# A change to a kernel

A Trainium2 kernel in Tile. Each change is traced through the code before it is run; then its result is given, and at the end why.

## The inputs

From the reference program:

~~~python
D_MODEL = 1024
BATCH = 1
SEQ = 512
DEPTH = 2
CTX_LEN = 256
GRID_W = 64
N_DIR = 2
MIX_W = 512
N_BRANCH = 3
HG_HEADS = 4
HG_DK = 128
HG_DV = MIX_W // HG_HEADS
ML_HEADS = 4
ML_DV = MIX_W // ML_HEADS
ML_DQK = ML_DV // 2
LRU_W = MIX_W
LRU_BLOCKS = 8
LRU_BD = LRU_W // LRU_BLOCKS
LRU_C = 8.0
CONV_W = 4
CONV_LEFT = 2
FFN_HIDDEN = ((8 * D_MODEL // 3 + 255) // 256) * 256
CHUNK = 64
EPS = 1e-6
NEG_BIG = -1e30
LB_TINY = 1e-30
IN_SIZES = (
    HG_HEADS * HG_DK,
    HG_HEADS * HG_DV,
    HG_HEADS * HG_DV,
    N_DIR * HG_HEADS * HG_DK,
    ML_HEADS * ML_DQK,
    ML_HEADS * ML_DQK,
    ML_HEADS * ML_DV,
    ML_HEADS * ML_DV,
    N_DIR * ML_HEADS,
    N_DIR * ML_HEADS,
    LRU_W,
    LRU_W,
    N_BRANCH * D_MODEL,
)
N_IN = sum(IN_SIZES)
ML_FGATE_IDX = 9
N_MIX_PARTS = 12
kernel_name = 'hybrid_hgrn2_mlstm_rglru_dit_trunk'
~~~

The reference program's inputs, by name, type and shape:

~~~text
x: float32 [1, 512, 1024]
c: float32 [1, 1024]
ctx: float32 [1, 256, 1024]
c_ctx: float32 [1024]
w_ada: float32 [2, 1024, 6144]
b_ada: float32 [2, 6144]
ln1: float32 [2, 1024]
w_in: float32 [2, 1024, 8208]
b_in: float32 [2, 8208]
hg_lb_raw: float32 [2, 2, 512]
hg_norm: float32 [2, 512]
ml_norm: float32 [2, 512]
conv_w: float32 [2, 4, 512]
conv_b: float32 [2, 512]
lru_gate_w: float32 [2, 2, 2, 8, 64, 64]
lru_gate_b: float32 [2, 2, 2, 512]
lru_lambda: float32 [2, 2, 512]
w_branch: float32 [2, 3, 512, 1024]
w_out: float32 [2, 1024, 1024]
ln2: float32 [2, 1024]
w_ffn_in: float32 [2, 1024, 5632]
w_ffn_out: float32 [2, 2816, 1024]
final_norm: float32 [1024]
~~~

## The kernel

This version passes the check below. Parts that the changes do not touch are left out, as marked.

~~~python
from contextlib import ExitStack
from itertools import chain
import concourse.bass as bass
import concourse.tile as tile
from concourse import mybir
from concourse._compat import with_exitstack
F32 = mybir.dt.float32
F32R = mybir.dt.float32r
I32 = mybir.dt.int32
U8 = mybir.dt.uint8
AF = mybir.ActivationFunctionType
OP = mybir.AluOpType
AX = mybir.AxisListType
D = 1024
NK = 8
CTX = 256
LAT = 512
T = CTX + LAT
NCH = 6
GW = 64
GR = 8
FFN = 2816
HID_PARTS = ((0, 8), (8, 8), (16, 6))
EPS = 1e-6
LRU_C = 8.0
GELU_C = 0.7978845608028654
O_Q, O_V, O_G, O_F = 0, 512, 1024, 1536
O_MQ, O_MK, O_MV, O_MO = 2560, 2816, 3072, 3584
O_IG, O_LX, O_LY, O_GATE = 4096, 4112, 4624, 5136
ORD = ((0, 1, 2, 3, 4, 5), (1, 0, 5, 4, 3, 2))
LEVELS = (1, 2, 4, 8, 16, 32, 64)
BUFS = {
    "q": 2, "F": 4, "K": 4, "Q": 3, "ks": 3, "kt": 2, "sd": 2, "o": 2, "th": 2, "z": 1, "v": 6,
    "bh": 8, "hid": 16, "gt": 2, "ny": 4, "tok": 6, "aw": 11, "jk": 1, "zs": 4, "adar": 2, "lt": 2, "xn": 8,
}
M_ORDER = (("v", 516), ("z", T), ("o", T), ("kt", T), ("ks", 384), ("F", T), ("sd", T), ("th", T), ("q", T), ("K", T), ("Q", T))
HOIST = 4000
@with_exitstack
def trunk_kernel(ctx: ExitStack, tc: tile.TileContext, a: dict, out: bass.AP):
    nc = tc.nc
    PSUM = bass.MemoryType.PSUM
    const = ctx.enter_context(tc.tile_pool(name="const", bufs=1))
    hp = ctx.enter_context(tc.tile_pool(name="hp", bufs=16))
    wp = ctx.enter_context(tc.tile_pool(name="wp", bufs=2))
    sm = ctx.enter_context(tc.tile_pool(name="sm", bufs=4))
    pp = ctx.enter_context(tc.tile_pool(name="pp", bufs=4, space=PSUM))
    dr = ctx.enter_context(tc.tile_pool(name="dr", bufs=1, space=bass.MemoryType.DRAM))
    n_names = [0]
    hoist = [0]
    part = [""]
    def nm(p):
        n_names[0] += 1
        return f"{part[0]}{p}{n_names[0]}"
    pool = [None]
    def S(tag, n=T, dt=F32, p=128):
        return pool[0].tile([p, n], dt, tag=tag, name=nm(tag), bufs=BUFS[tag])
    def phase(name, order=()):
        st = ExitStack()
        pool[0] = st.enter_context(tc.tile_pool(name=name, bufs=1, reuse_waits="tile"))
        for tag, n in order:
            S(tag, n)
        return st
    def H():
        return hp.tile([128, T], F32R, tag="h", name=nm("h"))
    def small(n, tag, p=128, dt=F32, bufs=4):
        return sm.tile([p, n], dt, tag=tag, name=nm(tag), bufs=bufs)
    def acc(dt=F32):
        return pp.tile([128, 512], dt, tag="acc", name=nm("acc"))
    def mx(dt=F32):
        return pp.tile([128, 512], dt, tag="mx", name=nm("mx"), bufs=2)
    def pl(dt=F32):
        return pp.tile([128, 512], dt, tag="pl", name=nm("pl"), bufs=2)
    def dram(shape):
        n = nm("d")
        return dr.tile(shape, F32, tag=n, name=n)
    def raw(ap, off, dims):
        return bass.AP(tensor=ap.tensor, offset=ap.offset + off, ap=[ap.ap[0]] + [list(d) for d in dims])
    V, ACT, G, PE = nc.vector, nc.scalar, nc.gpsimd, nc.tensor
    def ld(o, i):
        nc.sync.dma_start(o, i)
    ii = const.tile([128, 128], I32, name="ii")
    jj = const.tile([128, 128], I32, name="jj")
    G.iota(ii, pattern=[[0, 128]], base=0, channel_multiplier=1)
    G.iota(jj, pattern=[[1, 128]], base=0, channel_multiplier=0)
    ident = const.tile([128, 128], F32, name="ident")
    V.tensor_tensor(ident, ii, jj, op=OP.is_equal)
    ones = const.tile([128, 1], F32, name="ones")
    V.memset(ones, 1.0)
    crow = const.tile([16, 128], F32, name="crow")
    ld(crow[0:8], a["c"].rearrange("b (k p) -> (b k) p", p=128))
# ... lines 91 to 93 left out
    def tok_load(j0, j1):
        for j in range(j0, j1):
            t = S("tok", D)
            ld(t, a["ctx"][0, j * 128:(j + 1) * 128] if j < 2 else a["x"][0, (j - 2) * 128:(j - 1) * 128])
            tokst.append(t)
    def ada_src(l, s, j):
        return a["w_ada"][l][s * 256:(s + 1) * 256, j * 512:(j + 1) * 512].rearrange("(k p) c -> p k c", p=128)
    def aw_load(j):
        awt[j] = []
        for s in range(4):
            w = S("aw", 1024).rearrange("p (k c) -> p k c", k=2)
            ld(w, ada_src(0, s, j))
            awt[j].append(w)
    def rows(ap):
        return ap.rearrange("(r p) -> r p", p=128)
    vec = [{}, {}]
    negb, halfb = [None, None], [None, None]
    vtiles = []
    for l in range(2):
        specs = [
            [("b_ada", rows(a["b_ada"][l]), 48), ("ln1", rows(a["ln1"][l]), 8)],
            [("ln2", rows(a["ln2"][l]), 8), ("conv_w", a["conv_w"][l].rearrange("j (t p) -> (j t) p", p=128), 16),
             ("conv_b", rows(a["conv_b"][l]), 4),
# ... lines 117 to 123 left out
        for i, sp_ in enumerate(specs):
            n = sum(s[2] for s in sp_)
            vt_ = const.tile([128, n], F32, name=f"vec{l}{i}")
            vtiles.append((sp_, vt_, n))
            r = 0
            for name, src, k in sp_:
                vec[l][name] = vt_[:, r:r + k]
                r += k
    def vec_dma(i):
        sp_, vt_, n = vtiles[i]
        st = small(128, "vst", bufs=2)
        r = 0
        for name, src, k in sp_:
            ld(st[r:r + k], src)
            r += k
        return st
    def vec_load(i, st=None):
        _, vt_, n = vtiles[i]
        st = st or vec_dma(i)
        ps = pl()
        PE.transpose(ps[:, :n], st[:n], ident[:n, :n])
        V.tensor_copy(vt_, ps[:, :n])
    ps = pl()
    PE.transpose(ps[:, :16], crow, ident[:16, :16])
    csb = const.tile([128, 16], F32, name="csb")
    V.tensor_copy(csb, ps[:, :16])
    csg = const.tile([128, 16], F32, name="csg")
    ACT.activation(csg, csb, AF.Sigmoid)
    V.tensor_tensor(csg, csg, csb, op=OP.mult)
    csk = const.tile([128, 8, 2], F32, name="csk")
# ... lines 154 to 160 left out
    extra = [const.tile([128, T], F32, name=f"extra{i}") for i in range(2)]
    mod = [const.tile([128, 48, 2], F32, name=f"mod{l}") for l in range(2)]
    def split_w(w, n, wh, wl):
        ACT.activation(wh[:, :n], w[:, :n], AF.Copy)
        V.tensor_tensor(wl[:, :n], w[:, :n], wh[:, :n].bitcast(F32), op=OP.subtract)
    WN = 1088
    def wtiles():
        w = wp.tile([128, WN], F32, tag="w", name=nm("w"), bufs=2)
        wh = wp.tile([128, WN], F32R, tag="wh", name=nm("wh"), bufs=3)
        wl = wp.tile([128, WN], F32R, tag="wl", name=nm("wl"), bufs=3)
        return w, wh, wl
    def wload(src, r0, nk, c0, ncol, extra=None):
        with tc.high_priority(hoist[0]):
            w, wh, wl = wtiles()
            cw = ncol + (extra[1] if extra else 0)
            n = nk * cw
            v = w[:, :n].rearrange("p (k c) -> p k c", k=nk)
            ld(v[:, :, :ncol], src[r0:r0 + nk * 128, c0:c0 + ncol].rearrange("(k p) c -> p k c", p=128))
            if extra:
                ld(v[:, :, ncol:], src[r0:r0 + nk * 128, extra[0]:extra[0] + extra[1]].rearrange("(k p) c -> p k c", p=128))
            split_w(w, n, wh, wl)
        return (wh[:, :n].rearrange("p (k c) -> p k c", k=nk), wl[:, :n].rearrange("p (k c) -> p k c", k=nk))
    def ada_bias(l, j, p2):
        b = vec[l]["b_ada"][:, 4 * j:4 * j + 4]
        V.tensor_tensor(mod[l][:, 4 * j:4 * j + 4, :], p2, b[:, :, None].to_broadcast([128, 4, 2]), op=OP.add)
    def ada_pe(j):
        ps = pl()
        for s in range(4):
            w = awt[j][s]
            for k in range(2):
                kk = 2 * s + k
                PE.matmul(ps[0:2, :], csk[:, kk, :], w[:, k, :], start=kk == 0, stop=kk == 7)
        with tc.high_priority(HOIST):
            rw = S("adar", 512, p=2)
            V.tensor_copy(rw, ps[0:2, :])
            p2 = pl()
            for i in range(4):
                PE.transpose(p2[:, 2 * i:2 * i + 2], rw[:, i * 128:(i + 1) * 128], ident[0:2, 0:2])
            ada_bias(0, j, p2[:, 0:8].rearrange("p (i s) -> p i s", s=2))
    def ada_acc(ac, kk, wv):
        for i in range(2):
            if kk == 0:
                V.tensor_scalar(ac[i], wv, csk[:, kk, i:i + 1], None, op0=OP.mult)
            else:
                V.scalar_tensor_tensor(ac[i], wv, csk[:, kk, i:i + 1], ac[i], op0=OP.mult, op1=OP.add)
    def ada_reduce(l, j, ac):
        p2 = pl()
        for i in range(4):
            for k in range(2):
                PE.matmul(p2[:, 2 * i + k:2 * i + k + 1], ac[k][:, i * 128:(i + 1) * 128], ones, start=True, stop=True)
        ada_bias(l, j, p2[:, 0:8].rearrange("p (i s) -> p i s", s=2))
    def ada_steps(l, js):
        for j in js:
            ac = None
            for s in range(4):
                was, part[0] = part[0], f"ada{l}_{j}_"
                w = wp.tile([128, WN], F32, tag="w", name=nm("w"), bufs=2)
                wv = w[:, :1024].rearrange("p (k c) -> p k c", k=2)
                with tc.high_priority(HOIST):
                    ld(wv, ada_src(l, s, j))
                if s == 0:
                    ac = [S("ny", 512), S("ny", 512)]
                for k in range(2):
                    ada_acc(ac, 2 * s + k, wv[:, k, :])
                if s == 3:
                    ada_reduce(l, j, ac)
                part[0] = was
                yield
    nsc = [[const.tile([128, 8, 2], F32, name=f"nsc{l}{i}") for i in range(2)] for l in range(2)]
    def norm_scale(l, i, m0, m1):
        part = (1, 4)[i]
        lnv = vec[l][("ln1", "ln2")[i]]
        V.scalar_tensor_tensor(nsc[l][i][:, m0:m1], mod[l][:, part * 8 + m0:part * 8 + m1, :], 1.0,
                               lnv[:, m0:m1, None].to_broadcast([128, m1 - m0, 2]), op0=OP.add, op1=OP.mult)
    def rsqrt(o, x, shape, scale, eps, tag):
        n = 1
        for k in shape:
            n *= k
        def small(_, tg, dt=F32):
            t = sm.tile([128, n], dt, tag=tg, name=nm(tg))
            return t.rearrange("p (h c) -> p h c", h=shape[0]) if len(shape) > 1 else t
        h = small(n, tag + "h")
        V.tensor_scalar(h, x, scale, eps, op0=OP.mult, op1=OP.add)
        ti = small(n, tag + "i", dt=I32)
        V.tensor_scalar(ti, h.bitcast(I32), 1, None, op0=OP.logical_shift_right)
        V.tensor_scalar(ti, ti, -1, 0x5F3759DF, op0=OP.mult, op1=OP.add)
        y = ti.bitcast(F32)
        for it in range(3):
            t = small(n, tag + "t")
            V.tensor_tensor(t, y, y, op=OP.mult)
            V.scalar_tensor_tensor(t, t, -0.5, h, op0=OP.mult, op1=OP.mult)
            y2 = o if it == 2 else small(n, tag + "y")
            V.scalar_tensor_tensor(y2, t, 1.5, y, op0=OP.add, op1=OP.mult)
            y = y2
    def log1p_exp_neg_abs(o, x, n, tag):
        e = small(n, tag + "e", bufs=1)
        ACT.activation(e, x, AF.Abs)
        ACT.activation(e, e, AF.Exp, scale=-1.0)
        t = small(n, tag + "u", bufs=1)
        V.tensor_scalar(t, e, 2.0, None, op0=OP.add)
        V.reciprocal(t, t)
        V.tensor_tensor(e, e, t, op=OP.mult)
        y2 = small(n, tag + "v", bufs=1)
        V.tensor_tensor(y2, e, e, op=OP.mult)
# ... lines 265 to 268 left out
        V.scalar_tensor_tensor(p, p, 1.0, e, op0=OP.add, op1=OP.mult)
        V.tensor_scalar(o, p, 2.0, None, op0=OP.mult)
    class Stat:
        def __init__(self, n, w):
            self.n, self.w, self.sq = n, w, None
        def add(self, x):
            with tc.high_priority(HOIST):
                t = S("gt", self.w)[:, :self.n]
                ACT.activation(t, x, AF.Square)
                if self.sq is None:
                    self.sq = t
                else:
                    V.tensor_tensor(self.sq, self.sq, t, op=OP.add)
        def bcast(self):
            nch = self.n // 128
            ps = mx()
            for c in range(nch):
                PE.matmul(ps[:, c:c + 1], self.sq[:, c * 128:(c + 1) * 128], ones, start=True, stop=True)
            rs = small(nch, "nrs")
            rsqrt(rs, ps[:, :nch], (nch,), 1.0 / D, EPS, "nr")
            pb = mx()
            for c in range(nch):
                PE.transpose(pb[:, c * 128:(c + 1) * 128], rs[:, c:c + 1].to_broadcast([128, 128]), ident)
            return pb
    def norm_mod(l, i, xs, st, segs, hv):
        n = st.n
        with tc.high_priority(HOIST):
            pb = st.bcast()
        shift = (0, 3)[i]
        for m in range(NK):
            y = S("ny", 512)[:, :n]
            for o0, o1, s, view in segs:
                hi, lo = hv(m, o0, o1)
                sh = mod[l][:, shift * 8 + m, s:s + 1]
                yv = y[:, o0:o1]
                V.scalar_tensor_tensor(yv, xs[m][:, o0:o1], nsc[l][i][:, m, s:s + 1], pb[:, o0:o1], op0=OP.mult, op1=OP.mult)
                if view:
                    yv = view(yv)
                ACT.activation(hi, yv, AF.Identity, bias=sh)
                V.scalar_tensor_tensor(lo, yv, sh, hi.bitcast(F32), op0=OP.add, op1=OP.subtract)
    def dense(w, ah, al, groups, nk=NK, ao=0):
        wh, wl = w
        for off, n in groups:
            ps = acc()
            i = 0
            for k in range(nk):
                for A, B in ((wh, ah), (wh, al), (wl, ah)):
                    PE.matmul(ps[:, :n], A[:, k, :], B[k][:, off - ao:off - ao + n], start=(i == 0), stop=(i == 3 * nk - 1))
                    i += 1
            yield ps[:, :n], off, n
    ALL = ((0, 512), (512, 256))
    HG3 = ((0, 384), (384, 384))
    LATG = ((256, 512),)
    xsp = [dram([128, T]) for m in range(NK)]
    sp8, nsp8 = [], []
    lb = const.tile([128, 2, 8], F32, name="lb")
    oml = const.tile([128, 2, 8], F32, name="oml")
    lbm = const.tile([128, 2, 8], F32, name="lbm")
    def late_consts():
        for i in range(1, len(vtiles)):
            vec_load(i)
        for l in range(2):
            nb = const.tile([128, 32], F32, name=f"negb{l}")
            V.tensor_scalar(nb, vec[l]["b_lo"], -1.0, None, op0=OP.mult)
            negb[l] = nb
            hb = const.tile([128, 64], F32, name=f"halfb{l}")
            V.tensor_scalar(hb[:, :32], vec[l]["b_lo"], 0.5, None, op0=OP.mult)
            V.tensor_scalar(hb[:, 32:], vec[l]["b_hi"], 0.5, None, op0=OP.mult)
            halfb[l] = hb
    def lb_consts():
        lr = vec[0]["lb"].rearrange("p (l d) -> p l d", l=2)
        lmx = small(8, "lbmx", bufs=1)
        V.tensor_tensor(lmx, lr[:, 0], lr[:, 1], op=OP.max)
        le = small(16, "lbe", bufs=1).rearrange("p (l d) -> p l d", l=2)
        V.tensor_tensor(le, lr, lmx[:, None, :].to_broadcast([128, 2, 8]), op=OP.subtract)
        ACT.activation(le, le, AF.Exp)
        lsum = small(8, "lbs", bufs=1)
        V.tensor_tensor(lsum, le[:, 0], le[:, 1], op=OP.add)
        V.reciprocal(lsum, lsum)
        V.tensor_tensor(le, le, lsum[:, None, :].to_broadcast([128, 2, 8]), op=OP.mult)
        V.tensor_tensor(lb[:, 0], le[:, 0], le[:, 0], op=OP.subtract)
        V.tensor_tensor(lb[:, 1], le[:, 0], le[:, 1], op=OP.add)
# ... lines 351 to 353 left out
    def sp_consts():
        for l in range(2):
            nl = small(8, "spn", bufs=1)
            V.tensor_scalar(nl, vec[l]["lam"], -1.0, None, op0=OP.mult)
            l1 = small(8, "spl", bufs=1)
            log1p_exp_neg_abs(l1, nl, 8, "sp")
            V.tensor_scalar(nl, nl, 0.0, None, op0=OP.max)
            s8 = const.tile([128, 8], F32, name=f"sp8{l}")
            V.tensor_tensor(s8, nl, l1, op=OP.add)
            V.tensor_scalar(s8, s8, LRU_C, None, op0=OP.mult)
            n8 = const.tile([128, 8], F32, name=f"nsp8{l}")
            V.tensor_scalar(n8, s8, -1.0, None, op0=OP.mult)
            sp8.append(s8)
            nsp8.append(n8)
    hh = [H() for _ in range(NK)]
    hl = [H() for _ in range(NK)]
    part[0] = "st_"
    trs = small(6, "trs", bufs=1)
    tss = small(6, "tss", bufs=1)
    GRP = ((0, 2, 1), (2, 6, 0))
    tp = {}
    def st_norm(g):
        g0, g1, _ = GRP[g]
        for c in range(g0, g1):
            junk = S("jk", D)
            ACT.activation(junk, tokst[c], AF.Square, accum_out=tss[:, c:c + 1])
        with tc.high_priority(HOIST):
            rsqrt(trs[:, g0:g1], tss[:, g0:g1], (g1 - g0,), 1.0 / D, EPS, "tr")
            for c in range(g0, g1):
                V.tensor_scalar(tokst[c], tokst[c], trs[:, c:c + 1], None, op0=OP.mult)
    def st_transpose(g, m0):
        c0, c1, _ = GRP[g]
        for m in range(m0, m0 + 4):
            if g == 0 and m % 2 == 0:
                pc = mx()
            tp[m, g] = acc() if g else pc[:, (m % 2) * 256:(m % 2 + 1) * 256]
            for c in range(c0, c1):
                PE.transpose(tp[m, g][:, (c - c0) * 128:(c - c0 + 1) * 128], tokst[c][:, m * 128:(m + 1) * 128], ident)
    def st_mod(g, m0):
        c0, c1, s_ = GRP[g]
        n = (c1 - c0) * 128
        for m in range(m0, m0 + 4):
            sl = slice(c0 * 128, c1 * 128)
            sc, sh = nsc[0][0][:, m, s_:s_ + 1], mod[0][:, m, s_:s_ + 1]
            ps = tp[m, g]
            z = S("zs", 512)[:, :n]
# ... lines 400 to 411 left out
    ada_pe(2)
    norm_scale(0, 0, 0, 4)
    st_transpose(0, 0)
    st_mod(0, 0)
# ... lines 416 to 419 left out
    ada_pe(3)
    with tc.high_priority(HOIST):
        norm_scale(0, 0, 4, 8)
    for g in range(2):
        st_transpose(g, 4)
        with tc.high_priority(HOIST if g == 0 else 0):
            st_mod(g, 4)
    mlmask = const.tile([128, 2, 128], F32, name="mlmask")
    V.tensor_tensor(mlmask[:, 0], ii, jj, op=OP.is_le)
    V.tensor_tensor(mlmask[:, 1], ii, jj, op=OP.is_ge)
    V.tensor_scalar(mlmask, mlmask, 1.0, 1e30, op0=OP.subtract, op1=OP.mult)
    xr = const.tile([128, 128], I32, name="xr")
    V.tensor_tensor(xr, ii, jj, op=OP.bitwise_xor)
    lmask = {}
    for c in LEVELS:
        lt = S("lt", 128)
        V.tensor_scalar(lt, xr, float(2 * c), None, op0=OP.is_lt)
        lmask[c] = const.tile([128, 128], U8, name=f"lm{c}")
        V.scalar_tensor_tensor(lmask[c], xr, float(c), lt, op0=OP.is_ge, op1=OP.mult)
    stp.close()
    rst = const.tile([64, T], F32, name="rst")
# ... lines 441 to 443 left out
    Pm = [[const.tile([128, 3, 128], F32, name=f"P{i}{g}") for g in range(2)] for i in range(2)]
# ... lines 445 to 447 left out
    def bcol(l, c0):
        if c0 < 4096:
            return vec[l]["b_lo"][:, c0 // 128:c0 // 128 + 1]
        i = (c0 - 4112) // 128
        return vec[l]["b_hi"][:, i:i + 1]
    def nbcol(l, c0):
        return negb[l][:, c0 // 128:c0 // 128 + 1]
    def hbcol(l, c0):
        i = c0 // 128 if c0 < 4096 else 32 + (c0 - 4112) // 128
        return halfb[l][:, i:i + 1]
    qs = (nc.sync, nc.scalar)
    def layer(l, hh, hl):
        out_ch = range(NCH) if l == 0 else range(2, NCH)
        t0 = 0 if l == 0 else 256
        OG = ALL if l == 0 else LATG
        OT = slice(t0, T)
        no = T - t0
        c0_, nco = out_ch[0], len(out_ch)
        w_in = a["w_in"][l]
        def proj(c0, groups):
            w = wload(w_in, 0, NK, c0, 128)
            yield from dense(w, hh, hl, groups)
        def proj_tok(c0, ncol, extra, cb, ws=None):
            if ws is None:
                ws = [wload(w_in, kh * 512, 4, c0, ncol, extra) for kh in range(2)]
            n = ncol + (extra[1] if extra else 0)
            for c in range(NCH):
                ps = acc()
                i = 0
                for k in range(NK):
                    wh, wl = ws[k // 4]
                    for A, B in ((hh, wh), (hl, wh), (hh, wl)):
                        PE.matmul(ps[:, :n], A[k][:, c * 128:(c + 1) * 128], B[:, k % 4, :], start=(i == 0),
                                  stop=(i == 23))
                        i += 1
# ... lines 483 to 490 left out
        def v_half(hf):
            part[0] = f"L{l}v{hf}_"
            def cb(c, ps):
                V.tensor_tensor(vt[hf][c // 2][:, c % 2, :], ps[:, :256], vb[:, hf * 256:(hf + 1) * 256], op=OP.add)
            proj_tok(O_V + hf * 256, 256, None, cb, v0w if l == 0 and hf == 0 else None)
        def vhg(c, h):
            return vt[h // 2][c // 2][:, c % 2, (h % 2) * 128:(h % 2 + 1) * 128]
# ... lines 498 to 500 left out
        def head_norm_out(os_, nw, gts, zs, tagp, zt="z"):
            k = len(os_)
            red = small(k * 6, tagp + "red", bufs=2).rearrange("p (h c) -> p h c", h=k)
            for i, o in enumerate(os_):
# ... lines 505 to 511 left out
            for i, o in enumerate(os_):
                ov = o.rearrange("p (c v) -> p c v", c=NCH)[:, c0_:]
                V.tensor_tensor(ov, ov, rs[:, i, c0_:, None].to_broadcast([128, nco, 128]), op=OP.mult)
                z = S(zt)
                for off, n in OG:
                    ps = mx()
                    for c in range(off // 128, (off + n) // 128):
                        PE.transpose(ps[:, c * 128 - off:(c + 1) * 128 - off], o[:, c * 128:(c + 1) * 128], ident)
                    V.scalar_tensor_tensor(z[:, off:off + n], ps[:, :n], nw(i), gts[i][:, off:off + n], op0=OP.mult, op1=OP.mult)
                ld(zs[i][:, OT], z[:, OT])
        def hgrn(h):
            part[0] = f"L{l}hg{h}_"
            P = Pm[h % 2]
            q = S("q")
            gt = S("th")
            def silu_proj(dst, col):
                for ps, off, n in proj(col, OG):
                    sl = dst[:, off:off + n]
                    ACT.activation(sl, ps, AF.Sigmoid, bias=bcol(l, col))
                    V.scalar_tensor_tensor(sl, ps, bcol(l, col), sl, op0=OP.add, op1=OP.mult)
            silu_proj(q, O_Q + h * 128)
            F = [S("F").rearrange("p (d t) -> p d t", d=2) for g in range(2)]
            K = [S("K").rearrange("p (d t) -> p d t", d=2) for g in range(2)]
# ... lines 535 to 548 left out
            Q = []
# ... lines 550 to 565 left out
            def comp(X, c, a0, a1):
                n = (a1 - a0) * 128
                dims = [[2 * c, n // (2 * c)], [384 + c, 2]] + ([[1, c]] if c > 1 else [])
                return raw(X[:, 0, 0:1], a0 * 128, dims)
# ... lines 570 to 651 left out
        def lru(i):
# ... lines 653 to 657 left out
            cw = lambda j: vec[l]["conv_w"][:, j * 4 + i:j * 4 + i + 1]
            V.tensor_scalar(xc, x, cw(2), vec[l]["conv_b"][:, i:i + 1], op0=OP.mult, op1=OP.add)
            for s0, s1 in ((0, CTX), (CTX, T)):
                for j, dlt in ((0, -2), (1, -1), (3, 1)):
# ... lines 662 to 669 left out
            for d in range(2):
                s_r, s_i = S("K"), S("K")
                for z, dst in ((0, s_r), (1, s_i)):
                    bi = (d * 2 + z) * 4 + i
                    for off, n in ALL:
                        ps = pl()
                        PE.matmul(ps[:, :n], wg[:, 2 * d + z], xc[:, off:off + n], start=True, stop=True)
                        ACT.activation(dst[:, off:off + n], ps[:, :n], AF.Sigmoid, bias=vec[l]["gate_b"][:, bi:bi + 1])
                av = S("Q")
                ACT.activation(av, s_r, AF.Exp, scale=nsp8[l][:, d * 4 + i:d * 4 + i + 1])
# ... lines 680 to 689 left out
                else:
                    V.tensor_tensor_scan(hd[:, 255::-1], av[:, 255::-1], s_i[:, 255::-1], 0.0, op0=OP.mult, op1=OP.add)
                    V.tensor_tensor_scan(hd[:, 767:255:-1], av[:, 767:255:-1], s_i[:, 767:255:-1], hd[:, 0:1], op0=OP.mult, op1=OP.add)
                hs.append(hd)
            y, t2 = S("o"), S("sd")
            th = t2
# ... lines 696 to 705 left out
        for i in range(4):
            lru(i)
        part[0] = f"L{l}mg_"
        mv = [S("v", 516).rearrange("p (h v) -> p h v", v=129)[:, :4] for c in range(NCH)]
        Gi = S("ks", NCH * 64).rearrange("p (c r) -> p c r", c=NCH)
# ... lines 711 to 715 left out
            def cb(c, ps, hf=hf):
                V.tensor_tensor(mv[c][:, 2 * hf:2 * hf + 2, 0:128], ps[:, :256].rearrange("p (h v) -> p h v", h=2),
                                vbm[:, hf * 256:(hf + 1) * 256].rearrange("p (h v) -> p h v", h=2), op=OP.add)
                if hf == 1:
                    V.tensor_tensor(Gi[:, c].rearrange("p (d x) -> p d x", d=2)[:, :, 0:4],
                                    ps[:, 256:264].rearrange("p (d x) -> p d x", d=2),
                                    vbm[:, 512:520].rearrange("p (d x) -> p d x", d=2), op=OP.add)
                    V.tensor_tensor(fpre[:, c * 8:c * 8 + 8], ps[:, 264:272], vbm[:, 520:528], op=OP.add)
# ... lines 724 to 728 left out
        V.tensor_scalar(fpre, fpre, 0.0, None, op0=OP.min)
# ... lines 730 to 732 left out
        for Gx, R in ((Gi, Ri), (Gf, Rf)):
            for g in range(2):
                ps = mx()
                for c in range(3):
                    PE.transpose(ps[0:64, c * 128:(c + 1) * 128], Gx[:, 3 * g + c], ident)
                ACT.activation(R[:, g * 384:(g + 1) * 384], ps[0:64, :384], AF.Copy)
        m_, b_ = S("K", p=64), S("K", p=64)
# ... lines 740 to 751 left out
        V.tensor_tensor(Ri, Ri, b_, op=OP.subtract)
        V.tensor_tensor(b_, b_, m_, op=OP.subtract)
# ... lines 754 to 757 left out
        wi = S("Q", p=64)
        V.tensor_tensor(wi.rearrange("p (c t) -> p c t", t=128), uch, mp[:, :, None].to_broadcast([64, NCH, 128]), op=OP.add)
        ACT.activation(wi, wi, AF.Exp)
        du, dw = dram([8, T]), dram([8, T])
# ... lines 762 to 765 left out
        V.tensor_tensor(Rf.rearrange("p (c t) -> p c t", t=128), Ri.rearrange("p (c t) -> p c t", t=128),
                        ul[:, :, None].to_broadcast([64, NCH, 128]), op=OP.add)
        ACT.activation(Rf, Rf, AF.Exp)
        ACT.activation(m_, m_, AF.Exp, scale=-1.0)
        colt = []
        for nm_, R in (("cC", Ri), ("cW", Rf), ("cE", m_)):
            ct = small(NCH * 64, nm_, bufs=1)
            ps = mx()
            for c in range(NCH):
                PE.transpose(ps[:, c * 64:(c + 1) * 64], R[:, c * 128:(c + 1) * 128], ident[:64, :64])
            V.tensor_copy(ct, ps[:, :384])
            colt.append(ct.rearrange("p (c r) -> p c r", c=NCH))
        cC, cW, cE = colt
        def mlstm(p):
            part[0] = f"L{l}ml{p}_"
            qp, kp = S("q"), S("F")
            for ps, off, n in proj(O_MQ + p * 128, OG):
# ... lines 783 to 792 left out
            for g in range(2):
                ps = mx()
                for c in range(3):
                    PE.transpose(ps[:, c * 128:(c + 1) * 128], kp[:, (3 * g + c) * 128:(3 * g + c + 1) * 128], ident)
                ACT.activation(kt[:, g * 384:(g + 1) * 384], ps[:, :384], AF.Copy)
            wb, cst = [], []
            kws = []
            for d in range(2):
                kw = S("K")
                V.tensor_tensor(kw.rearrange("p (c h k) -> p c h k", c=NCH, h=2), kt.rearrange("p (c h k) -> p c h k", c=NCH, h=2),
                                cW[:, :, 32 * d + 2 * p:32 * d + 2 * p + 2, None].to_broadcast([128, NCH, 2, 64]), op=OP.mult)
                kws.append(kw)
            for d in range(2):
                w = S("K")
# ... lines 807 to 814 left out
                for i0 in (0, 3):
                    ups = mx()
                    for i in range(i0, min(i0 + 3, 5)):
                        c = ORD[d][i]
                        us[i] = ups[:, (i - i0) * 129:(i - i0 + 1) * 129]
                        for b in range(2):
                            PE.matmul(us[i][64 * b:64 * b + 64], kw[:, c * 128 + 64 * b:c * 128 + 64 * b + 64], mv[c][:, 2 * p + b, :],
                                      start=True, stop=True)
                for i in range(5):
                    c = ORD[d][i]
                    if i == 0:
                        V.tensor_copy(cs[:, 0], us[0])
                    else:
                        V.scalar_tensor_tensor(cs[:, i], cs[:, i - 1], dc[:, c:c + 1], us[i], op0=OP.mult, op1=OP.add)
                wb.append(w)
                cst.append(cs)
            hsl = [S("o"), S("o")]
            for c in out_ch:
# ... lines 833 to 843 left out
                for b in range(2):
                    ps = pl()
                    PE.matmul(ps[:, 0:128], kp[64 * b:64 * b + 64, c * 128:(c + 1) * 128],
                              qp[64 * b:64 * b + 64, c * 128:(c + 1) * 128], start=True, stop=True)
                    pu, uu = [t[:, :512].rearrange("p (d h t) -> p d h t", d=2, h=2)[:, :, b, :] for t in (pt, ub)]
                    V.tensor_tensor(pu, ps[:, None, 0:128].to_broadcast([128, 2, 128]), uu, op=OP.mult)
                for b in range(2):
                    po = mx()
                    for d in range(2):
                        ix = ORD[d].index(c) - 1
                        pv = po[:, d * 129:(d + 1) * 129]
                        k = 2 * d + b
                        PE.matmul(pv, pt[:, k * 128:(k + 1) * 128], mv[c][:, 2 * p + b, :], start=True, stop=ix < 0)
                        if ix >= 0:
                            PE.matmul(pv, wb[d][64 * b:64 * b + 64, c * 128:(c + 1) * 128],
                                      cst[d][64 * b:64 * b + 64, ix, :], start=False, stop=True)
                    rd = small(2, "mrd", bufs=4)
                    ACT.activation(rd, po[:, 0:258].rearrange("p (d v) -> p d v", v=129)[:, :, 128], AF.Abs)
# ... lines 862 to 865 left out
                    V.scalar_tensor_tensor(o, po[:, 129:257], rd[:, 1:2], o, op0=OP.mult, op1=OP.add)
            head_norm_out(hsl, lambda i: vec[l]["mln"][:, 2 * p + i:2 * p + i + 1], ths, zb[2 * p:2 * p + 2], "mn", "K")
        for p in range(2):
            mlstm(p)
        mpool.close()
        bpool = phase(f"B{l}")
        XO = t0
        def B(tag, dt=F32):
            return S(tag, no, dt)
        def gate(br, m, gt):
            col = O_GATE + br * D + m * 128
            for ps, off, n in proj(col, OG):
                ACT.activation(gt[:, off - XO:off - XO + n], ps, AF.Tanh, scale=0.5, bias=hbcol(l, col))
            return gt
        filler = iter(())
        if l == 0:
            filler = ada_steps(0, range(4, 10))
        part[0] = f"L{l}br0_"
        mg = [None] * NK
        for i, m in enumerate((6, 7, 0, 1, 2, 3, 4, 5)):
            mg[m] = gate(0, m, extra[i][:, :no] if i < 2 else B("hid"))
        mh, mlo = [], []
        for n_, (br, zs) in enumerate(((0, za), (2, zc), (1, zb))):
            part[0] = f"L{l}br{br}_"
            bh, bl = [], []
            for i in range(4):
# ... lines 892 to 895 left out
                V.tensor_tensor(zl, z, zh.bitcast(F32), op=OP.subtract)
                bh.append(zh)
                bl.append(zl)
            gts = [gate(br, m, B("gt")) for m in range(2)] if n_ else []
            for m in range(NK):
# ... lines 901 to 907 left out
                if n_ == 2:
                    h_, l_ = B("hid", F32R), B("hid", F32R)
                    ACT.activation(h_, mg[m], AF.Copy, scale=0.5)
                    V.scalar_tensor_tensor(l_, mg[m], 0.5, h_.bitcast(F32), op0=OP.mult, op1=OP.subtract)
                    mh.append(h_)
                    mlo.append(l_)
                    mg[m] = None
                next(filler, None)
                if n_ and m + 2 < NK:
                    gts.append(gate(br, m + 2, B("gt")))
        for _ in filler:
            pass
        part[0] = f"L{l}out_"
        GA = (0, 512) if l == 0 else (256, 256)
        GB = (512, 256)
        xs = []
        for m in range(NK):
            x = B("bh")
            if l == 0:
                tk = B("gt").rearrange("p (c t) -> p c t", t=128)
                ld(tk[:, 0:2], a["ctx"][0, :, m * 128:(m + 1) * 128].rearrange("(c p) d -> p c d", p=128))
                ld(tk[:, 2:6], a["x"][0, :, m * 128:(m + 1) * 128].rearrange("(c p) d -> p c d", p=128))
                for g in range(2):
                    ps = pl()
                    for c in range(3):
                        PE.transpose(ps[:, c * 128:(c + 1) * 128], tk[:, 3 * g + c], ident)
                    ACT.activation(x[:, g * 384:(g + 1) * 384], ps[:, :384], AF.Copy)
            else:
                ld(x, xsp[m][:, OT])
            xs.append(x)
        xn = xs if l == 0 else [S("xn", 512) for _ in range(NK)]
        h2h = [H() for _ in range(NK)]
        h2l = [H() for _ in range(NK)]
        def segs(off, n):
            return [(o, e, 1 if o < CTX else 0) for o, e in ((off, min(off + n, CTX)), (max(off, CTX), off + n)) if o < e]
        def resid(m, part, ps, off, n):
            for o, e, s_ in segs(off, n):
                xv = xn[m][:, o - XO:e - XO]
                with tc.high_priority(HOIST):
                    V.scalar_tensor_tensor(xv, ps[:, o - off:e - off], mod[l][:, part * 8 + m, s_:s_ + 1], xv, op0=OP.mult, op1=OP.add)
        if l == 0:
            norm_scale(0, 1, 0, 8)
        for off, n in (GA, GB):
            st = Stat(n, no)
            for m in range(NK):
                w = wload(a["w_out"][l], 0, NK, m * 128, 128)
                for ps, _, _ in dense(w, mh, mlo, ((off, n),), ao=XO):
                    if l == 0:
                        resid(m, 2, ps, off, n)
                    else:
                        c_ = (off - 256) // GR
                        xv = xs[m].rearrange("p (r c) -> p c r", c=GW)[:, c_:c_ + n // GR, :]
                        with tc.high_priority(HOIST):
                            V.scalar_tensor_tensor(xn[m][:, off - 256:off - 256 + n].rearrange("p (c r) -> p c r", r=GR),
                                               ps.rearrange("p (c r) -> p c r", r=GR), mod[l][:, 16 + m, 0:1], xv, op0=OP.mult, op1=OP.add)
                st.add(xn[m][:, off - XO:off - XO + n])
            norm_mod(l, 1, [x[:, off - XO:off - XO + n] for x in xn], st, [(o - off, e - off, s_, None) for o, e, s_ in segs(off, n)],
                     lambda m, o, e: (h2h[m][:, off + o:off + e], h2l[m][:, off + o:off + e]))
        w_fi, w_fo = a["w_ffn_in"][l], a["w_ffn_out"][l]
        if l == 0:
            filler = chain(ada_steps(0, (10, 11)), ada_steps(1, range(12)))
        hid = {}
        def ffn_in(j, up, w, groups):
            if not up:
                hid[j] = [B("gt"), None, None]
            elif hid[j][1] is None:
                hid[j][1:] = B("hid", F32R), B("hid", F32R)
            gt, zh, zl = hid[j]
            for ps, off, n in dense(w, h2h, h2l, groups):
                sl = slice(off - XO, off - XO + n)
                if not up:
                    ACT.activation(gt[:, sl], ps, AF.Sigmoid)
                    V.tensor_tensor(gt[:, sl], gt[:, sl], ps, op=OP.mult)
                else:
                    V.tensor_tensor(gt[:, sl], gt[:, sl], ps, op=OP.mult)
                    ACT.activation(zh[:, sl], gt[:, sl], AF.Copy)
                    V.tensor_tensor(zl[:, sl], gt[:, sl], zh[:, sl].bitcast(F32), op=OP.subtract)
        def wffn(j, up):
            return wload(w_fi, 0, NK, up * FFN + j * 128, 128)
        for pi, (j0, nj) in enumerate(HID_PARTS):
            part[0] = f"L{l}ffn{pi}_"
            units = [(j, up) for j in range(j0, j0 + nj) for up in range(2)]
            if pi == 0:
                ws = [wffn(*u) for u in units[:3]]
                for g in (GA, GB):
                    for u, w in zip(units[:3], ws):
                        if g is GB and not u[1]:
                            gt = hid[u[0]][0]
                            for ps, off, n in dense(w, h2h, h2l, (g,)):
                                sl = slice(off - XO, off - XO + n)
                                ACT.activation(gt[:, sl], ps, AF.Sigmoid)
                                V.tensor_tensor(gt[:, sl], gt[:, sl], ps, op=OP.mult)
                        else:
                            ffn_in(*u, w, (g,))
                units = units[3:]
            for j, up in units:
                for _ in range(1 + up):
                    next(filler, None)
                ffn_in(j, up, wffn(j, up), OG)
            dh = [hid[j][1] for j in range(j0, j0 + nj)]
            dl = [hid[j][2] for j in range(j0, j0 + nj)]
            if pi < 2:
                for m in range(NK):
                    w = wload(w_fo, j0 * 128, nj, m * 128, 128)
                    for ps, off, n in dense(w, dh, dl, OG, nk=nj, ao=XO):
                        resid(m, 5, ps, off, n)
        for _ in filler:
            pass
        if l == 0:
            norm_scale(1, 0, 0, 8)
            norm_scale(1, 1, 0, 8)
            nh, nl = [H() for _ in range(NK)], [H() for _ in range(NK)]
        else:
            nh = nl = None
            fnb = [B("bh") for _ in range(2)]
            for hf in range(2):
                ld(fnb[hf], bass.AP(tensor=a["final_norm"].tensor, offset=a["final_norm"][hf * 512:hf * 512 + 1].offset, ap=[[0, 128], [1, 512]]))
        for off, n in (GA, GB):
            if l == 0:
                st = Stat(n, no)
            else:
                tkp = [[t() for _ in range(2)] for t in (mx, pl)]
            for m in range(NK):
                w = wload(w_fo, j0 * 128, nj, m * 128, 128)
                for ps, _, _ in dense(w, dh, dl, ((off, n),), nk=nj, ao=XO):
                    resid(m, 5, ps, off, n)
                xv = xn[m][:, off - XO:off - XO + n]
                if l == 0:
                    st.add(xv)
                else:
                    for c in range(2):
                        PE.transpose(tkp[c][m // 4][:, (m % 4) * 128:(m % 4 + 1) * 128], xv[:, c * 128:(c + 1) * 128], ident)
            if l == 0:
                def hv(m, o, e):
                    if off + o < CTX:
                        return nh[m][:, off + o:off + e], nl[m][:, off + o:off + e]
                    r0, r1 = (off + o - CTX) // GW, (off + e - CTX) // GW
                    return [t[m][:, CTX:T].rearrange("p (c r) -> p r c", r=GR)[:, r0:r1, :] for t in (nh, nl)]
                norm_mod(1, 0, [x[:, off:off + n] for x in xn], st,
                         [(o - off, e - off, s_, (lambda y: y.rearrange("p (r c) -> p r c", c=GW)) if o >= CTX else None)
                          for o, e, s_ in segs(off, n)], hv)
                if off + n == T:
                    for m in range(NK):
                        ld(xsp[m][:, CTX:T], xn[m][:, CTX:T])
            else:
                for c in range(2):
                    ss = small(2, "fss")
                    for hf in range(2):
                        junk = S("ny", 512)
                        ACT.activation(junk, tkp[c][hf], AF.Square, accum_out=ss[:, hf:hf + 1])
                    s1 = small(1, "fs1")
                    V.tensor_tensor(s1, ss[:, 0:1], ss[:, 1:2], op=OP.add)
                    rs = small(1, "frs")
                    rsqrt(rs, s1, (1,), 1.0 / D, EPS, "fr")
                    cb_ = (off - 256) // GR + 16 * c
                    for hf in range(2):
                        o = B("bh")
                        V.scalar_tensor_tensor(o, tkp[c][hf], rs[:, 0:1], fnb[hf], op0=OP.mult, op1=OP.mult)
                        qs[hf].dma_start(out[0].rearrange("(r c) d -> c r d", c=GW)[cb_:cb_ + 16, :, hf * 512:(hf + 1) * 512], o)
        bpool.close()
        return nh, nl
    nh = layer(0, hh, hl)
    layer(1, nh[0], nh[1])
_INS = ['x', 'c', 'ctx', 'c_ctx', 'w_ada', 'b_ada', 'ln1', 'w_in', 'b_in', 'hg_lb_raw', 'hg_norm', 'ml_norm',
        'conv_w', 'conv_b', 'lru_gate_w', 'lru_gate_b', 'lru_lambda', 'w_branch', 'w_out', 'ln2',
        'w_ffn_in', 'w_ffn_out', 'final_norm']
_OUTS = [((1, 512, 1024), 'float32')]
def kernel(**inputs):
    import numpy as _np
    import concourse.bacc as _bacc
    import concourse.tile as _tile
    from concourse import mybir as _mybir
    from concourse.bass_utils import run_bass_kernel_spmd as _run
    nc = _bacc.Bacc("TRN2", target_bir_lowering=False, num_devices=1)
    arrays, args = {}, {}
    for name in _INS:
        v = _np.ascontiguousarray(inputs[name])
        arrays[f"in_{name}_dram"] = v
        args[name] = nc.dram_tensor(f"in_{name}_dram", v.shape, _mybir.dt.from_np(v.dtype), kind="ExternalInput").ap()
    outs = []
    for i, (shape, dtype) in enumerate(_OUTS):
        dt = _mybir.dt.from_np(_np.dtype(dtype))
        outs.append(nc.dram_tensor(f"out_{i}_dram", shape, dt, kind="ExternalOutput").ap())
    with _tile.TileContext(nc) as tc:
        trunk_kernel(tc, args, outs[0])
    r = _run(nc, [arrays], core_ids=[0])
    return r.results[0]["out_0_dram"]
~~~

## The check

Each version is built for the chip and then run in the instruction-level simulator with its race detector on. The run must end, and the outputs must be finite and agree with the reference within bounds. A version can fail by a data race, a semaphore race, a deadlock, NaN or inf, wrong values, a read of memory that it has not written, or a refusal by the build. The simulator fills memory that was never written with NaN and refuses most reads of bytes that still belong to an earlier tile. Tile gives a tile its slot at its first write; tiles of one tag take their slots in the order in which the code first writes them, while other ready work may be reordered; a deadlock over slots is found when the kernel is built. The race detector takes semaphore waits and drains, with what follows from them, as order. Queue order serves between TensorE's matmuls and transposes, except in the row-tile case below; on another engine it does not order a compute instruction's write after an earlier compute instruction's read, whatever the distance. It also counts as data races, when nothing orders them, two engines on one PSUM bank and 32-partition quadrant, reads included; two matmuls from different row tiles of one tiling mode into one bank and quadrant; and two Pool instructions in which different Q7 cores both read or both write the same 16 partitions, the cores being counted from each operand's start partition. A wait on an engine's compute instruction covers its earlier compute instructions. Most reads of SBUF or PSUM bytes last written under another tensor's name are refused, padding included.

## Change 1, to the kernel above

~~~diff
--- before.py
+++ after.py
@@ -35,6 +35,8 @@
 }
 M_ORDER = (("v", 516), ("z", T), ("o", T), ("kt", T), ("ks", 384), ("F", T), ("sd", T), ("th", T), ("q", T), ("K", T), ("Q", T))
 HOIST = 4000
+LOWER = 3000
+NHELD = 4
 @with_exitstack
 def trunk_kernel(ctx: ExitStack, tc: tile.TileContext, a: dict, out: bass.AP):
     nc = tc.nc
@@ -198,19 +200,23 @@
                 PE.transpose(p2[:, 2 * i:2 * i + 2], rw[:, i * 128:(i + 1) * 128], ident[0:2, 0:2])
             ada_bias(0, j, p2[:, 0:8].rearrange("p (i s) -> p i s", s=2))
     def ada_acc(ac, kk, wv):
-        for i in range(2):
+        for i in range(len(ac)):
             if kk == 0:
                 V.tensor_scalar(ac[i], wv, csk[:, kk, i:i + 1], None, op0=OP.mult)
             else:
                 V.scalar_tensor_tensor(ac[i], wv, csk[:, kk, i:i + 1], ac[i], op0=OP.mult, op1=OP.add)
     def ada_reduce(l, j, ac):
         p2 = pl()
+        n = len(ac)
         for i in range(4):
-            for k in range(2):
-                PE.matmul(p2[:, 2 * i + k:2 * i + k + 1], ac[k][:, i * 128:(i + 1) * 128], ones, start=True, stop=True)
-        ada_bias(l, j, p2[:, 0:8].rearrange("p (i s) -> p i s", s=2))
-    def ada_steps(l, js):
+            for k in range(n):
+                PE.matmul(p2[:, n * i + k:n * i + k + 1], ac[k][:, i * 128:(i + 1) * 128], ones, start=True, stop=True)
+        b = vec[l]["b_ada"][:, 4 * j:4 * j + 4]
+        V.tensor_tensor(mod[l][:, 4 * j:4 * j + 4, :n], p2[:, 0:4 * n].rearrange("p (i s) -> p i s", s=n),
+                        b[:, :, None].to_broadcast([128, 4, n]), op=OP.add)
+    def ada_steps(l, js, held=None):
         for j in js:
+            nv = 2 if l == 0 or j < 4 else 1
             ac = None
             for s in range(4):
                 was, part[0] = part[0], f"ada{l}_{j}_"
@@ -219,11 +225,14 @@
                 with tc.high_priority(HOIST):
                     ld(wv, ada_src(l, s, j))
                 if s == 0:
-                    ac = [S("ny", 512), S("ny", 512)]
+                    ac = [S("ny", 512) for _ in range(nv)] if held is None else [S("hid")[:, :512]]
                 for k in range(2):
                     ada_acc(ac, 2 * s + k, wv[:, k, :])
                 if s == 3:
-                    ada_reduce(l, j, ac)
+                    if held is None:
+                        ada_reduce(l, j, ac)
+                    else:
+                        held.append((l, j, ac))
                 part[0] = was
                 yield
     nsc = [[const.tile([128, 8, 2], F32, name=f"nsc{l}{i}") for i in range(2)] for l in range(2)]
@@ -945,8 +954,7 @@
                 xv = xn[m][:, o - XO:e - XO]
                 with tc.high_priority(HOIST):
                     V.scalar_tensor_tensor(xv, ps[:, o - off:e - off], mod[l][:, part * 8 + m, s_:s_ + 1], xv, op0=OP.mult, op1=OP.add)
-        if l == 0:
-            norm_scale(0, 1, 0, 8)
+        norm_scale(l, 1, 0, 8)
         for off, n in (GA, GB):
             st = Stat(n, no)
             for m in range(NK):
@@ -965,8 +973,8 @@
                      lambda m, o, e: (h2h[m][:, off + o:off + e], h2l[m][:, off + o:off + e]))
         w_fi, w_fo = a["w_ffn_in"][l], a["w_ffn_out"][l]
         if l == 0:
-            filler = chain(ada_steps(0, (10, 11)), ada_steps(1, range(12)))
-        hid = {}
+            filler = chain(ada_steps(0, (10, 11)), ada_steps(1, range(12 - NHELD)))
+        hid, held = {}, []
         def ffn_in(j, up, w, groups):
             if not up:
                 hid[j] = [B("gt"), None, None]
@@ -987,6 +995,8 @@
         for pi, (j0, nj) in enumerate(HID_PARTS):
             part[0] = f"L{l}ffn{pi}_"
             units = [(j, up) for j in range(j0, j0 + nj) for up in range(2)]
+            if l == 0 and pi == 2:
+                filler = chain(filler, ada_steps(1, range(12 - NHELD, 12), held))
             if pi == 0:
                 ws = [wffn(*u) for u in units[:3]]
                 for g in (GA, GB):
@@ -1015,7 +1025,6 @@
             pass
         if l == 0:
             norm_scale(1, 0, 0, 8)
-            norm_scale(1, 1, 0, 8)
             nh, nl = [H() for _ in range(NK)], [H() for _ in range(NK)]
         else:
             nh = nl = None
@@ -1064,6 +1073,9 @@
                         o = B("bh")
                         V.scalar_tensor_tensor(o, tkp[c][hf], rs[:, 0:1], fnb[hf], op0=OP.mult, op1=OP.mult)
                         qs[hf].dma_start(out[0].rearrange("(r c) d -> c r d", c=GW)[cb_:cb_ + 16, :, hf * 512:(hf + 1) * 512], o)
+        with tc.high_priority(-LOWER):
+            for args in held:
+                ada_reduce(*args)
         bpool.close()
         return nh, nl
     nh = layer(0, hh, hl)
~~~

### Trace

1. The hunks in order.
 - Constants `LOWER = 3000` and `NHELD = 4` are added.
 - `ada_acc` loops over `len(ac)`.
 - `ada_reduce` uses n = `len(ac)` columns per block and writes `mod[l][:, 4*j:4*j+4, :n]`.
 - `ada_steps` gets `held` and `nv = 2 if l == 0 or j < 4 else 1`. Accumulators are `nv` tiles of tag "ny", or one 512-wide slice of a "hid" tile in held mode. Held mode appends to a list in place of the reduce.
 - `norm_scale(l, 1, 0, 8)` now runs in both layers after the mixers. The layer 0 call `norm_scale(1, 1, 0, 8)` is removed.
 - The layer 0 filler covers j = 0..7 of layer 1, and at pi == 2 the held j = 8..11 are chained on.
 - At the end of the layer, `with tc.high_priority(-LOWER)` reduces the held entries. This touches tag "pl" and `mod[1]`.

2. `ada_acc` with one accumulator. At kk = 0, `V.tensor_scalar(ac[0], wv, csk[:, 0, 0:1], ...)` writes all 512 columns. At kk = 1..7, `scalar_tensor_tensor` adds in place on VectorE with SBUF operands. Only index i = 0 is taken, which is vector s = 0. The operands are legal and the accumulator is written before it is read.

3. `ada_reduce` indices. With n = 2: i = 0 gives columns 0, 1 and i = 3 gives columns 6, 7, as before. With n = 1: columns 0, 1, 2, 3, then `p2[:, 0:4]` viewed as [128, 4, 1]. Each matmul has start and stop set, so nothing accumulates across columns and a cleared written-bit does no harm. The output is `mod[l][:, 4j:4j+4, :1]`, matching shape [128, 4, 1]. The arithmetic is right for s = 0. Column 1 is simply not touched.

4. Which parts of `mod[1]` get column 1? For l = 1, j = 0..3 has nv = 2, so blocks 0..15 have both columns. For j = 4..7 nv = 1, so blocks 16..31 have column 0 only. Held j = 8..11 has a one-tile list, so blocks 32..47 have column 0 only. Before the change every reduce wrote both. This stays open until the readers are listed.

5. Does the filler run out properly? Layer 0 has 2·4 + 8·4 = 40 steps. At pi = 0, 13 units remain after three, (1,1) to (7,1): seven ups give 14 calls and six gates give 6, so 20. pi = 1 gives 8 + 16 = 24, total 44, so the 40 are done in pi = 1. Then `chain(filler, ada_steps(1, range(8, 12), held))` has 16 steps against 6·3 = 18 calls. `held is None` is false for the empty list, so held mode works and four tuples result.

6. Can the "hid" slots deadlock? BUFS gives 16. pi = 2 has 6·2 = 12 hidden tiles and the four held ones make 16, all live until the end. pi = 1 used 16, freed by its `w_fo` matmuls. The first held tile is first written at unit (16, 0), and needs a pi = 1 slot. Those matmuls need "w" tiles whose code order is earlier than the ada weight tile. The ada "w" tile then blocks only later "w" tiles. No cycle: 12 + 4 = 16 fits exactly. No further `B("hid")` follows in layer 0. The slot width is 768 fp32, and the held slice of 512 fits.

7. The late reduce. Each `pl()` tile is taken in code order within its tag, so layer 1's "pl" tiles come after these four. Their inputs are the held accumulators, complete in pi = 2, plus `ones` and `b_ada`. None waits on layer 1. The lower priority only delays them. It precedes `bpool.close()`, so the "hid" reads are recorded before the space is released. Readers of `mod[1]` blocks 32..47 come in layer 1's code, after the writes, and Tile orders them. Layer 1 itself holds nothing, so its loop is empty. Whether a negative argument is accepted is not shown in the code; no printed line forbids it.

8. Readers of `mod[1]` now.
 - `norm_scale(1, 0, 0, 8)` takes part 1, blocks 8..15, both columns, all written.
 - `norm_mod(1, 0, ...)` in layer 0 takes shift blocks 0..7 with s of 0 and 1: written.
 - Layer 1 output projection: `mod[l][:, 16 + m, 0:1]`, column 0: written.
 - `resid(m, 5, ...)` with offsets ≥ 256 gives s_ = 0 only: blocks 40..47, column 0: written.
 - `norm_mod(1, 1, ...)` has shift blocks 24..31, s = 0: written.
 - `norm_scale(l, 1, 0, 8)` at l = 1 takes part 4, `mod[1][:, 32:40, :]` with both columns, shape [128, 8, 2].

9. The last reader: who writes `mod[1][:, 32:40, 1]`? Blocks 32..39 are j = 8 and 9. Their only printed writer is the held `ada_reduce` with n = 1, slice `:n` = `:1`. `mod` is allocated as a `const` tile with bufs=1. Lines 154 to 160 stand before its allocation and so cannot fill it, and the earlier program needed no fill because every column was written. No printed memset exists. So the VectorE instruction in `norm_scale` reads eight never-written elements per partition.

10. Does that reach the output? It would put NaN into `nsc[1][1][:, :, 1]`. In layer 1 `segs` yields s = 0 for every piece (offsets 256 and 512), so `nsc[l][i][:, m, 0:1]` alone is used. The output values therefore would be right. The fault is the read itself, which the check does not allow.

11. Other places. The moved layer 0 call `norm_scale(0, 1, 0, 8)` is the same as before, with both columns of j = 8, 9 written by `ada_steps(0, range(4, 10))`. "ny" for j = 4..7 takes one tile in place of two, well under four. No new PSUM tag appears; Tile serialises the "pl" bank between TensorE writes and the VectorE read. SBUF space does not grow. The omitted parts of mlstm, hgrn and the others do not touch these names in the diff.

12. Weighing. Slots, filler counts and the late reduce hold. One fault is certain on every schedule: column 1 of `mod[1]` blocks 32..39 is read in layer 1 by `norm_scale` without ever being written. The forecast is a failure as a read of never-written memory. The nearest alternative is the same event reported as a NaN on the way, and a pass is possible only if an unused NaN goes unnoticed.

Verdict before the run: it reads memory that it has not written, or goes out of bounds (chance of passing: 12 in 100).

### Result

The version read memory that it had not written, or went out of bounds.

~~~text
RuntimeError: Attempt to read data for sbuf tensor mod1_144 (id: 42) accessed memory that's partially uninitialized
~~~

## Trying a fix

Step 9 found it. Tensor `mod1_144` is `mod[1]`; the partial gap is column 1 of blocks 32 to 39, which `norm_scale(1, 1, 0, 8)` reads. The repair must restrict that read to column 0, keeping the one-column accumulators.

~~~diff
--- before.py
+++ after.py
@@ -239,7 +239,8 @@
     def norm_scale(l, i, m0, m1):
         part = (1, 4)[i]
+        n = 2 if l == 0 or i == 0 else 1
         lnv = vec[l][("ln1", "ln2")[i]]
-        V.scalar_tensor_tensor(nsc[l][i][:, m0:m1], mod[l][:, part * 8 + m0:part * 8 + m1, :], 1.0,
-                               lnv[:, m0:m1, None].to_broadcast([128, m1 - m0, 2]), op0=OP.add, op1=OP.mult)
+        V.scalar_tensor_tensor(nsc[l][i][:, m0:m1, :n], mod[l][:, part * 8 + m0:part * 8 + m1, :n], 1.0,
+                               lnv[:, m0:m1, None].to_broadcast([128, m1 - m0, n]), op0=OP.add, op1=OP.mult)
     def rsqrt(o, x, shape, scale, eps, tag):
         n = 1
~~~

For l = 1, i = 1, the operands become [128, 8, 1] and only written column 0 is read. `norm_mod(1, 1, ...)` uses s = 0 throughout, so unwritten column 1 of `nsc[1][1]` has no reader. The other three scale tiles keep both columns. No tile or slot is added. The remaining risk is a later fault, such as a race or an omitted reader, hidden by the early stop; a pass is likely. Chance of passing: 90 in 100.

The patched version passed the check.

The run confirms that nothing needed the unwritten column. The patch cures the fault, keeps all of the change and adds no order; it was not run on a chip. The try's "must restrict that read" is too strong: writing column 1 of blocks 32 to 39 before the read would also supply it and keep the one-column accumulators. No other printed place needs mending.

## Why change 1 failed

The deciding rule is that a VectorE instruction may not read SBUF memory that was never written, even where its result is later thrown away. It is the checker's rule.

Before the change, two accumulators per j made `ada_reduce` write both columns of every block of `mod[1]`, so the full-width read in `norm_scale` was covered.

On a chip the instruction would compute from leftover bytes into column 1 of `nsc[1][1]`, which the printed layer 1 code never uses. By the code, only the checker objects.

The trace in hindsight. Steps 4, 8 and 9 decided it: they tracked which columns each j writes, listed the readers, and found `norm_scale` on blocks 32..39. Step 10 correctly showed that the output does not use the bad column.

The counts hold on recounting: 40 filler steps against 44 calls, 16 held steps against 18, 12 + 4 = 16 "hid" tiles.

Step 11's claim that the omitted parts do not touch the changed names rests on unseen lines. The open doubts of steps 6 and 7, the exact fit of "hid" and the argument `-LOWER`, are settled by the patched version, which keeps both and passes. Step 12's alternative of an unnoticed NaN is settled by the refusal.

To carry over. When a change stops producing part of a tile because the values are unused, list every reader of that tile and compare its slice with the columns still written, including readers whose result in that column is thrown away.
